# A change to a kernel

A Trainium2 kernel in Tile. Each change is traced through the code before it is run; then its result is given, and at the end why.

## The inputs

From the reference program:

~~~python
D_MODEL = 1024
BATCH = 1
SEQ = 2048
DEPTH = 1
N_META = 16
D_SSM = D_MODEL // 2
D_POOL = D_MODEL - D_SSM
SSM_GROUP = 16
SSM_GROUPS = D_SSM // SSM_GROUP
SSM_STATE = 64
POOL_WINDOWS = (2, 4, 8, 16)
POOL_GROUPS = len(POOL_WINDOWS)
POOL_GROUP_DIM = D_POOL // POOL_GROUPS
D_FF = ((8 * D_MODEL // 3 + 255) // 256) * 256
STEP_MIN = 1e-3
STEP_MAX = 1e-1
EPS = 1e-6
_first_inputs = first_inputs
_narrow_inputs = first_inputs
CHUNK = 64
D_MIX = D_MODEL
D_ATT = D_MIX // 2
N_ATT_HEADS = 8
ATT_HEAD_DIM = D_ATT // N_ATT_HEADS
LEFT_CHUNKS = 8
BAND = (LEFT_CHUNKS + 1) * CHUNK
REL_CLIP = 128
D_GLA_V = D_MIX - D_ATT
N_GLA_HEADS = 4
D_GLA_K = D_GLA_V // 2
GLA_HEAD_K = D_GLA_K // N_GLA_HEADS
GLA_HEAD_V = D_GLA_V // N_GLA_HEADS
GLA_LOW_RANK = 16
GLA_TAU = 16.0
D_PLE = 256
LN_EPS = 1e-5
RMS_EPS = 1e-6
DEEPNORM_ALPHA = (2.0 * DEPTH) ** 0.25
DEEPNORM_BETA = (8.0 * DEPTH) ** -0.25
D_IN_PROJ = 4 * D_ATT + 2 * D_GLA_K + 2 * D_GLA_V + GLA_LOW_RANK
def setup_inputs(seed=0):
    out = dict(first_inputs(seed))
    for name, value in second_inputs(seed + 1).items():
        if name != "x":
            out[name + "_2"] = value
    return out
def setup_inputs(seed=0):
    import zlib
    import numpy as np
    out = dict(_drawn_inputs(seed))
    spreads = {}
    factors = {}
    for name, (base, spread) in spreads.items():
        noise = np.random.default_rng([zlib.crc32(name.encode()), seed]).standard_normal(out[name].shape)
        drawn = base * np.exp(spread * noise) if base else spread * noise
        out[name] = __import__('jax').numpy.asarray(drawn.astype(out[name].dtype))
    for name, factor in factors.items():
        out[name] = (out[name] * factor).astype(out[name].dtype)
    return out
~~~

## The kernel

This version passes the check below. Parts that the changes do not touch are left out, as marked.

~~~python
from contextlib import ExitStack
import concourse.bass as bass
import concourse.tile as tile
from concourse import mybir
F32 = mybir.dt.float32
F32R = mybir.dt.float32r
I32 = mybir.dt.int32
AF = mybir.ActivationFunctionType
ALU = mybir.AluOpType
PSUM = bass.MemoryType.PSUM
D = 1024
KT = 8
S = 2048
# ... lines 14 to 17 left out
NB = 384
T = 8
NCH = L // T
NCR = S // T
# ... lines 22 to 24 left out
NFF = 22
# ... lines 26 to 30 left out
class Build:
# ... lines 32 to 35 left out
    def tt(self, o, x, y, op, eng=None):
        return (eng or self.dve).tensor_tensor(out=o, in0=x, in1=y, op=op)
    def ts(self, o, x, s1, op0, s2=None, op1=None, eng=None):
        kw = {} if op1 is None else {"op1": op1}
        (eng or self.dve).tensor_scalar(out=o, in0=x, scalar1=s1, scalar2=s2, op0=op0, **kw)
    def stt(self, o, x, s, y, op0, op1):
        return self.dve.scalar_tensor_tensor(out=o, in0=x, scalar=s, in1=y, op0=op0, op1=op1)
    def fn(self, o, x, func, **kw):
        return self.act.activation(out=o, in_=x, func=func, **kw)
    def load(self, o, i):
        self.nc.sync.dma_start(out=o, in_=i)
    def store(self, o, i):
        self.nc.scalar.dma_start(out=o, in_=i)
    def rstd(self, p, ps, n, scale, eps, name, bufs=1, keep=None):
        v = (keep or p).tile([128, n], F32, tag=name, name=name, bufs=bufs)
        self.ts(v, ps, scale, ALU.mult, eps, ALU.add)
        return self.rsqrt(p, v, n)
    def rsqrt(self, p, v, n):
# ... lines 54 to 57 left out
        self.stt(t, t, -0.5, v, ALU.mult, ALU.mult)
        self.stt(v, t, 1.5, y, ALU.add, ALU.mult)
        return v
    def load_raw(self, wp, src, shape, keep=None, eng=None):
        if keep is not None and keep is self.fin:
            raw = keep.tile(shape, F32, tag=f"wr{shape[1]}", name="wr", bufs=1)
        else:
            raw = wp.tile(shape, F32, tag="wr", name="wr", bufs=2)
        self.load(raw, src)
        return raw, wp, shape, keep, eng
    def split_w(self, raw, wp, shape, keep=None, eng=None):
        if shape[1] == 2 and not keep:
            t = self.w2.tile([128, 2, 2, 128], F32R, tag="w2", name="w2")
            hi, lo = t[:, 0], t[:, 1]
            self.fn(hi, raw, AF.Copy)
            self.tt(lo, raw, hi.bitcast(F32), ALU.subtract, eng=eng or self.pool)
            return hi, lo
        bufs, n = wp.bufs, ""
        if keep:
            bufs, n = 5, str(shape[1])
        with ExitStack() as ctx:
            if keep is not None and keep is self.fin:
                for i in self.last:
                    ctx.enter_context(self.tc.issue_after(i.ins))
            return self.split_in(raw, keep or wp, shape, bufs, n, eng)
    def split_in(self, raw, p, shape, bufs, n, eng):
        hi = p.tile(shape, F32R, tag="wh" + n, name="wh", bufs=bufs)
        self.fn(hi, raw, AF.Copy)
        lo = p.tile(shape, F32R, tag="wl" + n, name="wl", bufs=bufs)
        self.tt(lo, raw, hi.bitcast(F32), ALU.subtract, eng=eng or self.pool)
        return hi, lo
    def load_w(self, *d, **k):
        return self.split_w(*self.load_raw(*d, **k))
    def weights(self, stage):
        a, sh = self.a, [128, KT, 128]
        if stage == "out":
            for _ in range(3):
                for m in range(8):
# ... lines 96 to 106 stand in the diff
                        yield a[src][m], sh, None, None
                else:
                    for i in range(4):
                        yield a[src][i // 2, i % 2], [128, 4, n], None, None
        def gate(m, keep=None):
            yield a["w_ple_gate_2"][m], sh, keep, self.dve if m % 2 else None
            yield a["w_ple_2"][m], [128, 2, 128], keep, self.dve
        for b in range(4):
            for m in range(8):
                yield a["w_out_2"][m], sh, None, self.dve if m % 2 else None
                if b == 3 and m >= 3:
                    yield from gate(m, self.fin)
            for m in range(8 if b < 3 else 3):
                yield from gate(m)
    def get_w(self, ahead=1):
        def more():
            d = next(self.w_all, None)
            if d is not None:
                self.w_raw.append(self.load_raw(self.wp, *d))
            return bool(self.w_raw)
        while len(self.w_next) < 1 + ahead and (self.w_raw or more()):
            self.w_next.append(self.split_w(*self.w_raw.pop(0)))
        if not self.w_raw:
            more()
        return self.w_next.pop(0)
    def mm3(self, ps, hi, lo, xh, xl, first=True, last=True):
        n = len(hi)
        for k in range(n):
            self.pe.matmul(ps, lhsT=hi[k], rhs=xh[k], start=(first and k == 0), stop=False)
            self.pe.matmul(ps, lhsT=hi[k], rhs=xl[k], start=False, stop=False)
            self.pe.matmul(ps, lhsT=lo[k], rhs=xh[k], start=False, stop=(last and k == n - 1))
    def tree(self, p, sq, n, eng, tag):
        t4 = p.tile([128, 4, n], F32, tag=tag + "4", name="t4")
        eng.tensor_tensor(out=t4, in0=sq[:, 0:4], in1=sq[:, 4:8], op=ALU.add)
        eng.tensor_tensor(out=t4[:, 0:2], in0=t4[:, 0:2], in1=t4[:, 2:4], op=ALU.add)
        t1 = p.tile([128, n], F32, tag=tag + "1", name="t1")
        eng.tensor_tensor(out=t1, in0=t4[:, 0], in1=t4[:, 1], op=ALU.add)
        return t1
    def run(self):
        tc, a = self.tc, self.a
        with ExitStack() as ctx:
# ... lines 148 to 154 stand in the diff
                                    ("gg_d", [512, S], F32), ("gv_d", [S, 528], F32), ("mix_d", [D, S], F32)):
                setattr(self, name, dram.tile(shape, dt, name=name))
            const = self.const = ctx.enter_context(tc.tile_pool(name="const", bufs=1))
            self.vec = {}
            self.phase_mix()
            self.phase_main()
    def setup(self):
        const, a = self.const, self.a
        for names, n in ((("norm2_g", "final_norm_g", "ln_in_g_2", "ln_in_b_2", "ln_g_2", "ln_b_2", "b_ple_gate_2"), KT),
                         (("ssm_norm_g", "pool_norm_g", "gla_norm_g_2"), 4)):
# ... lines 165 to 167 left out
    def phase_mix(self):
        tc, a = self.tc, self.a
        g1 = self.vec["norm1_g"] = self.const.tile([128, KT], F32, name="v_norm1_g")
# ... lines 171 to 180 left out
        with ExitStack() as ctx:
            sp = self.sp = ctx.enter_context(tc.tile_pool(name="ssm", bufs=1))
            psx = self.psx = ctx.enter_context(tc.tile_pool(name="psx", bufs=2, space=PSUM))
            xp = ctx.enter_context(tc.tile_pool(name="xa", bufs=1, side="right"))
            wp = self.wpa = ctx.enter_context(tc.tile_pool(name="wpa", bufs=4, side="right"))
# ... lines 186 to 189 left out
            with tc.tile_pool(name="sst", bufs=1) as self.st_:
                ws = []
                for b in range(NBLK):
                    if b == 0:
                        ws = [self.load_w(wp, a["w_in"][0], [128, KT, 128])]
                    xh, xl = self.mix_load(b, xp)
                    self.mix_square(b, xp)
                    if b == 0:
                        ws += [self.load_w(wp, a["w_in"][m], [128, KT, 128], eng=self.dve) for m in range(1, 4)]
# ... lines 199 to 217 left out
            todo, n, prev = [], 0, None
            for b in range(NBLK):
                xh, xl = self.mix_load(b, xp)
# ... lines 221 to 275 left out
        self.same = self.sr.tile([128, T, 16], F32, name="same", bufs=1)
# ... lines 277 to 282 left out
        ps = self.psx.tile([128, NCR], F32, tag="y", name="yst")
        self.pe.matmul(ps, lhsT=self.same.rearrange("p a b -> p (a b)"), rhs=self.yacc, start=True, stop=True)
# ... lines 285 to 298 left out
    def mix_load(self, b, xp):
# ... lines 300 to 303 left out
        for q in range(4):
            raw = xp.tile([128, 2, NB], F32, tag="xraw", name="xraw", bufs=3)[:, :, 0:n]
            self.load(raw, xv[:, 2 * q:2 * q + 2, t0:t0 + n])
            hi = xp.tile([128, 2, NB], F32R, tag="xh", name="xh", bufs=6)
            lo = xp.tile([128, 2, NB], F32R, tag="xl", name="xl", bufs=6)
            for i in range(2):
                k = 2 * q + i
                h, l_ = hi[:, i, 0:n], lo[:, i, 0:n]
# ... lines 312 to 325 left out
        tiles = self.tiles_of(b)
# ... lines 327 to 331 left out
        ps = psa.tile([128, NB], F32, tag="acc", name="r1_ps")
# ... lines 333 to 338 left out
    def mix_u(self, b, m, w, xh, xl, xp, psa):
        hi, lo = w
        t0, n = BLOCKS[b]
        ps = psa.tile([128, NB], F32, tag="acc", name="acc")[:, 0:n]
# ... lines 343 to 351 left out
    def mix_v(self, i, c, ws, xh, xl, xp, psa):
        n = c.stop - c.start
        ps = psa.tile([128, 512], F32, tag="acc", name="acc")
        for k in range(KT):
            j = 4 * (k % 2)
            hi, lo = (w[:, j:j + 4].rearrange("p a b -> p (a b)") for w in ws[k // 2])
# ... lines 358 to 363 left out
    def mix_pool(self, i, vt, prev, xp, psa):
        ps = psa.tile([128, 4, 128], F32, tag="acc", name="band_ps")
# ... lines 366 to 380 left out
        sq = self.wpa.tile([128, KT, 128], F32, tag="wr", name="vsq", bufs=2)[:, 0:4]
# ... lines 382 to 392 left out
    def ssm_params(self):
        sp, a = self.sp, self.a
        tt, ts, stt = self.tt, self.ts, self.stt
        def pt(name, shape=None):
            return sp.tile(shape or [128, G], F32, name=name)
        def tmp(name, shape=None, bufs=1):
            return self.st_.tile(shape or [128, G], F32, tag="tmp_" + name, name="tmp_" + name, bufs=bufs)
# ... lines 400 to 510 left out
        for _ in range(3):
# ... lines 512 to 566 left out
    def sl(self, name, shape, bufs=2):
# ... lines 568 to 570 left out
        tt, pool, dve = self.tt, self.pool, self.dve
# ... lines 572 to 588 left out
        ps = psx.tile([128, GB, 128], F32, tag="y", name="m1t_ps")
# ... lines 590 to 593 left out
        ps = psx.tile([16, GB, 128], F32, tag="y", name="k_ps")
# ... lines 595 to 625 left out
    def ssm_run(self, bt):
        psx, tt, pool = self.psx, self.tt, self.pool
        def tl(name, shape, bufs=2):
# ... lines 629 to 635 left out
        for g in range(GB):
# ... lines 637 to 663 left out
            sq = self.yacc if gi == 0 else tl("th", [128, NCR])
# ... lines 665 to 670 left out
    def split(self, o_hi, o_lo, x, eng=None):
        self.fn(o_hi, x, AF.Copy)
        self.tt(o_lo, x, o_hi.bitcast(F32), ALU.subtract, eng=eng or self.pool)
    def add_sq(self, s, x, first, eng=None):
        if first:
            self.fn(s, x, AF.Square)
            return
        t = self.tmp("sq", 2)
        self.fn(t, x, AF.Square)
        self.tt(s, s, t, ALU.add, eng=eng or self.pool)
    def total(self, s, psp=None, tag="st", bufs=1):
        if psp is None and self.ffn:
            tag, bufs = "ps", 8
        ps = (psp or self.ps).tile([128, 512], F32, tag=tag, name="st", bufs=bufs)
        hi = self.tp.tile([128, 512], F32R, tag="sq", name="sq", bufs=2)
        self.tot_n += 1
        lo = self.tp.tile([128, 512], F32R, tag="rr" if self.fp is not None and self.tot_n % 2 else "rs_t", name="sl")
        self.fn(hi, s, AF.Copy)
        self.tt(lo, s, hi.bitcast(F32), ALU.subtract)
        self.pe.matmul(ps, lhsT=self.ones_r, rhs=hi, start=True, stop=False)
        self.pe.matmul(ps, lhsT=self.ones_r, rhs=lo, start=False, stop=True)
        return ps
    def phase_main(self):
        tc = self.tc
        self.tot_n, self.credit, self.rate, self.fill, self.todo, self.ev_n = 0, 0.0, 0.0, [], [], 0
        self.bg, self.ffn, self.slot_n, self.r2_todo = [], False, 0, []
        self.fp = self.fin = None
        with ExitStack() as ctx:
            x0 = ctx.enter_context(tc.tile_pool(name="xring0", bufs=16, side="right"))
            self.tp = ctx.enter_context(tc.tile_pool(name="tmp", bufs=1, side="right"))
            self.wp = ctx.enter_context(tc.tile_pool(name="wring", bufs=2, side="right"))
# ... lines 702 to 704 left out
            self.ts(self.g2s, self.vec["ssm_norm_g"], 0.5, ALU.mult)
            self.hb = self.tp.tile([128, KT], F32, name="hb")
            self.ts(self.hb, self.vec["b_ple_gate_2"], 0.5, ALU.mult)
            self.r2, self.acc = {}, {}
            self.w_all, self.w_raw, self.w_next = self.weights("out"), [], []
            with tc.tile_pool(name="ffn", bufs=1) as self.fp:
                self.xr.append(self.fp)
                with tc.tile_pool(name="psf", bufs=8, space=PSUM) as self.ps:
                    self.ffn = True
                    self.w_next.append(self.get_w(0))
                    self.xm = {b: [None] * KT for b in range(4)}
                    for part in (1, 0):
                        ins = [self.mix_in(b, part) for b in (0, 1)]
                        self.bg = ins
                        self.run_bg()
                        if part:
                            start = self.mix_start()
                    self.bg = [self.mix_in(b, part) for b in (2, 3) for part in (1, 0)]
                    self.mix_out((0, 1), start)
                    self.run_bg()
                    self.bg = [self.gu_in(0)]
                    self.mix_out((2,), steps=(4, 6))
# ... lines 727 to 733 stand in the diff
                            self.bg = [self.gu_in(1)]
                        else:
# ... lines 736 to 742 stand in the diff
                    self.ffn = False
                self.xr.pop()
            self.fp = None
            self.w2 = ctx.enter_context(tc.tile_pool(name="w2", bufs=1))
            self.ps_p = ctx.enter_context(tc.tile_pool(name="psp", bufs=2, space=PSUM))
            self.ps_v = ctx.enter_context(tc.tile_pool(name="psv", bufs=2, space=PSUM))
            with tc.tile_pool(name="att", bufs=1) as self.ap_, tc.tile_pool(name="gla", bufs=1) as self.gp, \
                    tc.tile_pool(name="pss", bufs=1, space=PSUM) as self.ps_s, \
                    tc.tile_pool(name="pst", bufs=2, space=PSUM) as self.ps_t:
# ... lines 752 to 757 left out
                self.stage, self.rate = 0, 2.0
                self.proj_half(0, 1, xs)
                xs = self.proj_in(1)
                self.stage, self.rate = 1, 3.0
                self.proj_half(1, 0, xs)
                self.stage = 2
                self.proj_half(1, 1, xs)
                self.stage, self.rate = 3, 2.4
# ... lines 766 to 770 left out
            with tc.tile_pool(name="fin", bufs=1) as self.fin, tc.tile_pool(name="psn", bufs=2, space=PSUM) as self.ps_n:
                self.out_block(3, xin)
    def x1(self, name, at=None):
        if self.ffn and at is None:
# ... lines 775 to 778 left out
        p = self.xr[self.x_n % 36 >= 16 if at is None else at]
        self.x_n += 1
        return p.tile([128, 512], F32R, tag="x", name=name)
    def xtile(self, at=None):
        return self.x1("xh", at), self.x1("xl", at)
    def tmp(self, tag, bufs=1, name=None):
        return self.tp.tile([128, 512], F32, tag=tag, name=name or tag, bufs=bufs)
    def bg_step(self, n=1):
        while n and self.bg:
            if next(self.bg[0], None) is None:
                self.bg.pop(0)
            else:
                n -= 1
    def run_bg(self):
        while self.bg:
            self.bg_step()
    def halves(self, x, f, eng=None):
        self.fn(x[0], f, AF.Copy)
        self.tt(x[1], f, x[0].bitcast(F32), ALU.subtract, eng=eng)
    def mix_in(self, b, part):
# ... lines 799 to 801 left out
        r = self.tmp("s", 2)
# ... lines 803 to 806 left out
        for k in range(4):
            x = self.xtile()
            raw, f = self.tmp("raw", 4), self.tmp("t", 2)
            if part:
                self.load(raw, self.yp_d[k * 128:(k + 1) * 128, t0:t0 + 512])
                self.stt(f, raw, self.vec["pool_norm_g"][:, k:k + 1], r, ALU.mult, ALU.mult)
            else:
                self.load(by_t(raw), self.ys_d[k, :, :, t0 // T:t0 // T + 64].rearrange("t p c -> p t c"))
                self.stt(by_c(f), raw.rearrange("p (t c) -> p c t", t=T), self.g2s[:, k:k + 1],
                         r.rearrange("p (t c) -> p c t", t=T), ALU.mult, ALU.mult)
            self.halves(x, f, self.pool if k % 2 else None)
# ... lines 818 to 820 left out
    def mix_mm(self, ps, w, b, part):
        ks = range(4 * part, 4 * part + 4)
        x = self.xm[b]
        self.mm3(ps, [w[0][:, k] for k in ks], [w[1][:, k] for k in ks], [x[k][0] for k in ks], [x[k][1] for k in ks],
                 first=part == 1, last=part == 0)
    def mix_ps(self):
        return self.ps.tile([128, 512], F32, tag="ps", name="mo", bufs=8)
    def mix_start(self):
        out = []
        for m in range(2):
            w = self.get_w(0 if m else 1)
            pss = [self.mix_ps() for _ in range(2)]
            for i in range(2):
                self.mix_mm(pss[i], w, i, 1)
            out.append((w, pss))
        return out
# ... lines 837 to 843 stand in the diff
                for part in (1, 0)[m < len(start):]:
                    self.mix_mm(pss[i], w, b, part)
                c = slice(b * 512, b * 512 + 512)
                xr, h = self.tmp("raw", 4), self.tmp("t", 2)
                self.load(xr, a["x"][m * 128:(m + 1) * 128, NMETA + c.start:NMETA + c.stop])
                self.tt(h, pss[i], xr, ALU.add)
                self.store(self.h1_d[m * 128:(m + 1) * 128, c], h)
                self.add_sq(ss[i], h, m == 0)
            if m == 2:
                for x in before:
                    self.mix_r2(*x)
            if (m or not start) and m in steps:
                self.bg_step()
        self.r2_todo = list(zip(bs, ss))
        if last:
            self.gu_prime()
            for _ in self.gw_steps:
                pass
    def mix_r2(self, b, ss):
        r = self.rstd(self.tp, self.total(ss), 512, 1.0 / D, EPS, "rr")
        self.store(self.r2_d[b:b + 1], r[0:1])
    def gu_in(self, half):
        r = []
        for i in range(2):
            t = self.fp.tile([128, 512], F32, tag="st2", name="r2", bufs=2)
            self.load(t, self.r2_d[2 * half + i:2 * half + i + 1].to_broadcast([128, 512]))
            r.append(t)
        self.xg = {p: [] for p in (1, 2, 6, 5, 7, 3, 4)}
        g = self.vec["norm2_g"]
        def fetch(k):
# ... lines 874 to 880 stand in the diff
        four = fetch(0)
        yield 1
        for k in range(4):
            for f, kk, i in four:
                self.stt(f, f, g[:, kk:kk + 1], r[i], ALU.mult, ALU.mult)
            b11, b12, b21, b22 = (f[0] for f in four)
            t1 = self.fp.tile([128, 512], F32, tag="ls", name="t1", bufs=3)
            self.tt(t1, b12, b11, ALU.subtract)
            self.tt(b12, b22, b12, ALU.subtract)
# ... lines 890 to 892 left out
            self.halves(x[1], b11)
            self.halves(x[2], b21)
            self.tt(b11, b22, t1, ALU.subtract)
            self.halves(x[6], b11, self.pool)
            self.halves(x[5], t1)
            self.halves(x[7], b12)
            self.halves(x[3], b22, self.pool)
            self.tt(b21, b21, b11, ALU.subtract)
            self.halves(x[4], b21)
            for p in x:
                self.xg[p].append(x[p])
            if k < 3:
                four = fetch(k + 1)
            yield 1
    def gu_load(self, j, up):
        if up:
            t = self.fp.tile([128, KT, 128], F32, tag="wru", name="wru", bufs=2)
        else:
            t = self.wp.tile([128, KT, 128], F32, tag="wr", name="wr", bufs=2)
        self.load(t, self.a["w_up" if up else "w_gate"][j])
# ... lines 913 to 918 stand in the diff
            w[p] = (h[:, lo4], l_[:, lo4])
            if q:
                w[q] = (h[:, hi4], l_[:, hi4])
        put(1, 2, *self.split_in(rg, self.wp, [128, KT, 128], 2, "", None))
# ... lines 923 to 930 stand in the diff
        self.tt(s2, ru[:, hi4], ru[:, lo4], ALU.subtract)
        th = self.fp.tile([128, 4, 128], F32R, tag="wth", name="wth", bufs=1)
        tl = self.fp.tile([128, 4, 128], F32R, tag="wtl", name="wtl", bufs=1)
        self.halves((th, tl), s2)
        put(6, None, th, tl)
        self.tt(rg[:, lo4], rg[:, lo4], s2, ALU.add)
        self.tt(rg[:, hi4], rg[:, hi4], s2, ALU.subtract)
        yield 1
        sh = self.fp.tile([128, KT, 128], F32R, tag="wsh", name="wsh", bufs=1)
        sl = self.fp.tile([128, KT, 128], F32R, tag="wsl", name="wsl", bufs=1)
        self.halves((sh, sl), rg)
        put(5, 3, sh, sl)
        yield 1
# ... lines 944 to 949 stand in the diff
    def gu_half(self, half):
        def product(ps, p, first, last):
            hi, lo = w[p]
            x = self.xg[p]
            ks = range(4)
            for k in ks:
                for n, (l_, r_) in enumerate(((hi, 0), (hi, 1), (lo, 0))):
                    self.pe.matmul(ps, lhsT=l_[:, k], rhs=x[k][r_], start=(first and k == n == 0),
                                   stop=(k == 3 and n == 2), skip_group_check=True)
        def bank(name):
            return self.ps.tile([128, 512], F32, tag="ps", name=name, bufs=8)
        def gated(g):
            th = self.tmp("raw", 4)
# ... lines 963 to 974 stand in the diff
            s1 = self.tmp("t", 2)
            self.fn(s1, pa, AF.Copy)
            product(pb, 2, True, True)
            self.tt(s1, pb, s1, ALU.add)
            h0 = gated(s1)
# ... lines 980 to 990 stand in the diff
            pc = bank("pc")
            product(pc, 5, True, False)
            p5 = self.tmp("raw", 4)
            self.fn(p5, pc, AF.Copy)
            next(nw, None)
            product(pa, 7, False, False)
            self.tt(p5, pa, p5, ALU.add)
            product(pc, 3, False, True)
# ... lines 999 to 1089 stand in the diff
    def proj_in_steps(self):
        self.ffn, self.x_n, self.xs1 = False, 20, []
        self.ffn = True
        for i in range(2):
            xs = []
            for k in range(KT):
                n = 20 + i * 16 + 2 * k
                xs += self.load_x(self.h2_d, slice(i * 512, i * 512 + 512), k + 1, k, int(n % 36 >= 16))
                yield 1
            self.xs1.append(xs)
    def norm(self, b):
        vec = self.vec
        gf = vec["final_norm_g"]
        c = slice(b * 512, b * 512 + 512)
        sq, sz, kept = self.stats[b % 2]
        def tiles(k):
            out = []
            for i in range(k, min(k + 2, KT)):
                if kept:
                    out.append((i, kept[i]))
                    continue
                t = self.fp.tile([128, 512], F32, tag="nh", name="nh", bufs=2)
# ... lines 1112 to 1118 stand in the diff
        r = self.rstd(self.tp, self.total(sq), 512, 1.0 / D, EPS, "ls", 3, self.fp)
        ts = tiles(0)
        yield 1
        sv = self.tmp("s", 2)
        for k in range(0, KT, 2):
            for i, z in ts:
                self.stt(z, z, gf[:, i:i + 1], mt, ALU.mult, ALU.subtract)
                self.add_sq(sv, z, i == 0)
                if not kept:
                    self.store(self.h3_d[i * 128:(i + 1) * 128, c], z)
            ts = tiles(k + 2)
            yield 1
        ts = tiles(0)
        yield 1
        pv = self.total(sv)
        sr = self.tmp("s", 2)
        self.tt(sr, r, r, ALU.mult)
        self.tt(sr, sr, pv, ALU.mult)
        s = self.rstd(self.tp, sr, 512, 1.0 / D, LN_EPS, "ls", 3, self.fp)
        self.tt(s, s, r, ALU.mult)
        yield 1
        for k in range(0, KT, 2):
            for i, z in ts:
                self.stt(z, z, vec["ln_in_g_2"][:, i:i + 1], s, ALU.mult, ALU.mult)
                self.fn(z, z, AF.Identity, bias=vec["ln_in_b_2"][:, i:i + 1])
                self.store(self.h2_d[i * 128:(i + 1) * 128, c], z)
            ts = tiles(k + 2)
            yield 1
    def step(self):
        for g in self.todo.pop(0) if self.todo else ():
            next(g, None)
    def pump(self, n=1.0):
        self.credit = min(self.credit + n * self.rate, 3.0)
        while self.credit >= 1 and self.fill and self.fill[0][0] <= self.stage:
            self.credit -= 1
            self.advance()
    def advance(self):
        if next(self.fill[0][1], None) is None:
            self.fill.pop(0)
    def drain(self, block):
        while self.fill and not {("a", block), ("g", block)} <= self.made:
            self.advance()
    def both(self, x, nx, y, ny):
        c = 0
        while nx or ny:
            c += ny
            if nx and next(x, None) is None:
# ... lines 1166 to 1168 left out
            while c >= nx and ny:
                c -= nx
                if next(y, None) is None:
# ... lines 1172 to 1174 left out
                if not nx:
                    c = 0
    def mmp(self, ps, w, x):
        hi, lo = w
        for k in range(0, KT, 4):
            ks = range(k, k + 4)
            self.mm3(ps, [hi[:, j] for j in ks], [lo[:, j] for j in ks], [x[j][0] for j in ks], [x[j][1] for j in ks],
                     first=k == 0, last=k == 4)
            self.pump(0.5)
# ... lines 1184 to 1190 stand in the diff
            self.tt(x[1], raw, x[0].bitcast(F32), ALU.subtract)
            xs.append(x)
        return xs
    def proj_in(self, half):
        return [self.load_x(self.h2_d, slice(half * 1024 + i * 512, half * 1024 + i * 512 + 512)) for i in range(2)]
    def bank(self, n, name):
        if self.ffn:
            return self.ps.tile([128, 512], F32, tag="ps", name=name, bufs=8)[:, 0:n]
        return self.ps_p.tile([128, n], F32, tag="p", name=name)
    def evac(self):
        self.ev_n += 1
        if self.fp is not None:
            return self.slot([128, 512], F32, "ev")
        return self.tmp("s", 2) if self.ev_n % 4 < 2 else self.tmp("t", 2)
    def proj_half(self, half, part, xs):
        a = self.a
        t0 = half * 1024
        def tokens(src, n, done):
            for cb in range(2):
                ws = [self.get_w(), self.get_w(0)]
                for t in range(8):
                    pt = self.bank(n, "pv")
                    x = xs[t // 4]
                    c = slice((t % 4) * 128, (t % 4) * 128 + 128)
                    for k in range(KT):
                        whi, wlo = ws[k // 4]
                        xh, xl = x[k][0][:, c], x[k][1][:, c]
                        self.pe.matmul(pt, lhsT=xh, rhs=whi[:, k % 4], start=(k == 0), stop=False)
                        self.pe.matmul(pt, lhsT=xh, rhs=wlo[:, k % 4], start=False, stop=False)
                        self.pe.matmul(pt, lhsT=xl, rhs=whi[:, k % 4], start=False, stop=(k == KT - 1))
                    self.pump(0.5)
                    done(cb, t0 + t * 128, pt)
                    if half == part == 0:
                        self.bg_step()
        def put_v(cb, t, pt):
            o = self.evac().bitcast(F32R).rearrange("p (j e x d) -> p j e x d", j=2, e=2, x=2)
            pv = pt.rearrange("p (j e d) -> p j e d", j=2, e=2)
            for e in range(2):
                self.fn(o[:, :, e, e], pv[:, :, e], AF.Copy)
            for e in range(2):
                self.tt(o[:, :, e, 1 - e], pv[:, :, e], o[:, :, e, e].bitcast(F32), ALU.subtract)
            self.store(self.vh_d[t:t + 128, cb * 512:(cb + 1) * 512], o.rearrange("p j e x d -> p (j e x d)").bitcast(F32))
# ... lines 1233 to 1241 left out
        for dst, tiles, scale in ((("q", 4, -0.125), ("k", 4, 1.0)),
# ... lines 1243 to 1245 left out
            for m in range(tiles):
                w = self.get_w()
                for i in range(2):
# ... lines 1249 to 1251 left out
                    if dst in "qk":
                        hi, lo = (self.evac().bitcast(F32R) for _ in range(2))
# ... lines 1254 to 1266 left out
    def bias_table(self):
        for h in range(8):
            e, f = (self.fp.tile([128, 512], F32, tag="nh", name="e", bufs=2) for _ in range(2))
            self.load(e[:, 0:257], self.a["rel_rev"][:, h])
            self.ts(e[:, 0:257], e[:, 0:257], -1.0, ALU.mult)
            self.dve.tensor_copy(out=f, in_=e[:, 0:1].to_broadcast([128, 512]))
            c = self.eb_d[:, h * 768:(h + 1) * 768]
            self.store(c[:, 0:512], f)
            self.store(c[:, 512:768], e[:, 1:257])
            yield 1
# ... lines 1277 to 1351 left out
    def att_turn(self, cur, ch):
# ... lines 1353 to 1361 left out
        hi, lo = self.PT[0][ch], self.PT[1][ch]
        self.fn(hi[:, o], tp[:, o], AF.Copy)
        self.tt(lo[:, o], tp[:, o], hi[:, o].bitcast(F32), ALU.subtract)
    def att_out(self, cur):
# ... lines 1366 to 1376 left out
        hi, lo = slice(e * 64, e * 64 + 64), slice(64 - e * 64, 128 - e * 64)
        tmp = self.tmp("sq", 2)[:, 0:256]
# ... lines 1379 to 1417 left out
    def gla_part(self, nbs):
        units = [(2 * nb + b, hp) for nb in nbs for b in range(2) for hp in range(2)]
        nxt = self.gla_gates(*units[0])
        yield 1
        for n, (b, hp) in enumerate(units):
            u = self.gla_inputs(*nxt)
            yield 1
            for pr in range(2):
                x = self.gla_inner(u, pr)
                yield 1
                if pr == 0 and n + 1 < len(units):
                    nxt = self.gla_gates(*units[n + 1])
# ... lines 1430 to 1439 left out
        tl, tt = self.gl_tile, self.tt
# ... lines 1441 to 1458 left out
        self.fn(az, z, AF.Abs, bias=b)
        self.ts(mn, z, b, ALU.add, 0.0, ALU.min)
        self.fn(az, az, AF.Exp, scale=-1.0)
        self.fn(az, az, AF.Ln, bias=self.ones[:, 0:1])
# ... lines 1463 to 1466 left out
        self.fn(eL, Lc, AF.Exp, scale=1.0 / 16)
        self.fn(en, Lc, AF.Exp, scale=-1.0 / 16)
# ... lines 1469 to 1471 left out
        self.fn(ed, ed, AF.Exp, scale=1.0 / 16)
# ... lines 1473 to 1476 left out
        tl, tt = self.gl_tile, self.tt
# ... lines 1478 to 1485 left out
        tt(kp, k, eL, ALU.mult, eng=self.pool)
        tt(ed, k, ed, ALU.mult, eng=self.pool)
# ... lines 1488 to 1496 left out
        at, kt = self.attm[pr % 2], self.ktp[pr % 2]
# ... lines 1498 to 1506 left out
    def gla_outer(self, u, pr, hp, x):
        kn, kp, kd, dec, gv, O = u
        at, kt = x
# ... lines 1510 to 1516 left out
        for h in range(2):
            self.pe.matmul(op[:, h], lhsT=gv[:, pr, h * 128:(h + 1) * 128], rhs=at[:, h], start=(h == 0), stop=False,
                           skip_group_check=True)
# ... lines 1520 to 1531 left out
    def gla_norm(self, u, nb, hp):
        O = u[5]
        c0 = slice(nb * 256, (nb + 1) * 256)
        sq = self.tmp("sq", 2)
        self.fn(sq, O.rearrange("p a b -> p (a b)"), AF.Square)
        ps = self.total(sq, self.ps_v, "v", 2)
# ... lines 1538 to 1542 left out
        self.fn(gt, gg, AF.Tanh, scale=0.5)
# ... lines 1544 to 1555 left out
    def out_block(self, b, xin, nxt=None):
# ... lines 1557 to 1560 left out
        rr, xin, kept = [], None, []
# ... lines 1562 to 1583 left out
        for m in range(KT):
# ... lines 1585 to 1589 left out
            if m == 5 and nxt is not None:
                self.drain(nxt)
                xin = self.out_in(nxt, 0)
        n = self.out_norm(b, res)
        self.todo = [[n], [n], [n]]
# ... lines 1595 to 1611 left out
        self.last = ia, self.stt(r, th, 0.5, r, ALU.mult, ALU.add)
    def last_gates(self, c, rr, pp, ws):
        N = 256
        norms = []
        tiles = [self.x1("res", 0).bitcast(F32) for _ in range(KT)]
        for m in range(3):
            self.out_gate(m, self.get_w(), self.get_w(), rr, pp, tiles[m], slice(0, 512))
        for part in range(2):
            cs = slice(part * N, part * N + N)
            res = [t[:, cs] for t in tiles]
            sz = self.fin.tile([128, N], F32, tag="sz", name="sz", bufs=1)
# ... lines 1623 to 1636 left out
        for _ in range(2):
            next(norms[1], None)
    def last_norm(self, cols, h, pm, N, last):
# ... lines 1640 to 1643 left out
        for k in range(KT):
            self.tt(h[k], h[k], mz, ALU.subtract, eng=self.pool if k % 3 == 2 else self.dve)
            sq = p.tile([128, N], F32, tag="sq", name="sq", bufs=3)
# ... lines 1647 to 1663 left out
    def out_norm(self, b, h):
        vec = self.vec
        sz = self.tmp("s", 2)
# ... lines 1667 to 1669 left out
        ps = self.total(sz, self.ps_v, "v", 2)
# ... lines 1671 to 1676 left out
        ps = self.total(sv, self.ps_v, "v", 2)
# ... lines 1678 to 1683 left out
def layouts(i):
# ... lines 1685 to 1692 left out
    def w(m):
        K,N=m.shape
# ... lines 1695 to 1740 left out
~~~

## The check

Each version is built for the chip and then run in the instruction-level simulator with its race detector on. The run must end, and the outputs must be finite and agree with the reference within bounds. A version can fail by a data race, a semaphore race, a deadlock, NaN or inf, wrong values, a read of memory that it has not written, or a refusal by the build. The simulator fills memory that was never written with NaN and refuses most reads of bytes that still belong to an earlier tile. Tile gives a tile its slot at its first write; tiles of one tag take their slots in the order in which the code first writes them, while other ready work may be reordered; a deadlock over slots is found when the kernel is built.

## Change 1, to the kernel above

~~~diff
--- before.py
+++ after.py
@@ -96,11 +96,6 @@
                     yield a["w_out"][m], sh, None, None if m % 2 else self.dve
             return
         for _ in range(2):
-            for j in range(NFF):
-                yield a["w_down"][j], sh, None, None
-        if stage == "down0":
-            return
-        for _ in range(2):
             for src, n in (("w_av", 256), ("w_in_2", 16), ("w_gv", 264), ("w_in_2", 20)):
                 if src == "w_in_2":
                     for m in range(n - 16 and 16, n):
@@ -148,7 +143,7 @@
             dram = ctx.enter_context(tc.tile_pool(name="dram", bufs=1, space=bass.MemoryType.DRAM))
             for name, shape, dt in (("u_d", [4, T, 128, NCH], F32), ("yp_d", [512, S], F32), ("ys_d", [4, T, 128, NCR], F32),
                                     ("h1_d", [D, S], F32), ("h2_d", [D, S], F32), ("r2_d", [4, 512], F32), ("ryp_d", [1, S], F32), ("rys_d", [T, NCR], F32),
-                                    ("h3_d", [D, S], F32), ("hid_d", [4, NFF, 128, 2, 512], F32),
+                                    ("h3_d", [D, S], F32), ("hd_d", [2, 7, NFF // 2, 128, 512], F32), ("sd_d", [4, NFF // 2, 128, 512], F32),
                                     ("eb_d", [128, 8 * 768], F32), ("qh_d", [512, S], F32), ("ql_d", [512, S], F32),
                                     ("kh_d", [512, S], F32), ("kl_d", [512, S], F32), ("vh_d", [S, 1024], F32),
                                     ("ag_d", [512, S], F32), ("gq_d", [256, S], F32), ("gk_d", [256, S], F32),
@@ -727,7 +722,7 @@
                     self.mix_out((3,), steps=(1, 4), last=True)
                     self.run_bg()
                     for half in range(2):
-                        self.bg = [self.norm(0), self.norm(1)] if half else [self.bias_table()]
+                        self.bg = [self.norm(1), self.norm(0)] if half else [self.bias_table()]
                         self.gu_half(half)
                         self.run_bg()
                         if half == 0:
@@ -736,7 +731,7 @@
                             self.bg = [self.proj_in_steps()]
                         self.down(half)
                         self.run_bg()
-                    self.bg = [self.norm(2), self.norm(3)]
+                    self.bg = [self.norm(3), self.norm(2)]
                     xs = self.xs1
                     self.proj_half(0, 0, xs)
                     self.run_bg()
@@ -837,7 +832,8 @@
     def mix_out(self, bs, start=(), steps=range(8), last=False):
         a = self.a
         before, self.r2_todo = self.r2_todo, []
-        ss = [self.fp.tile([128, 512], F32, tag="hid" if bs[0] else "st2", name="ss", bufs=2) for _ in bs]
+        ss = [self.fp.tile([128, 512], F32, tag="st2" if len(bs) > 1 else "hc" if bs[0] == 2 else "hd",
+                           name="ss", bufs=len(bs)) for _ in bs]
         for m in range(8):
             w, pss = start[m] if m < len(start) else (self.get_w(), [self.mix_ps() for _ in bs])
             for i, b in enumerate(bs):
@@ -874,7 +870,7 @@
             out = []
             for n, (kk, i) in enumerate(((k, 0), (k, 1), (k + 4, 0), (k + 4, 1))):
                 t0 = half * 1024 + i * 512
-                f = self.tmp("s", 2) if n % 2 else self.fp.tile([128, 512], F32, tag="nh", name="nh", bufs=2)
+                f = self.tmp("t" if half else "s", 2) if n % 2 else self.fp.tile([128, 512], F32, tag="nh", name="nh", bufs=2)
                 self.load(f, self.h1_d[kk * 128:(kk + 1) * 128, t0:t0 + 512])
                 out.append((f, kk, i))
             return out
@@ -913,6 +909,8 @@
         return t
     def gu_w(self, j):
         rg, ru = self.gu_raws
+        nxt = self.gu_js[j + 1:j + 2]
+        j = self.gu_js[j]
         w = self.gw = {}
         lo4, hi4 = slice(0, 4), slice(4, 8)
         def put(p, q, h, l_):
@@ -923,8 +921,8 @@
         yield 1
         if ru is None:
             ru = self.gu_load(j, True)
-        if j + 1 < NFF:
-            self.gu_raws = [self.gu_load(j + 1, up) for up in (False, True)]
+        if nxt:
+            self.gu_raws = [self.gu_load(nxt[0], up) for up in (False, True)]
         self.tt(ru[:, lo4], rg[:, lo4], ru[:, lo4], ALU.subtract, eng=self.pool)
         yield 1
         s2 = self.tmp("sq", 2).rearrange("p (a b) -> p a b", a=4)
@@ -944,6 +942,7 @@
         put(7, 4, *self.split_in(ru, self.wp, [128, KT, 128], 2, "", None))
         yield 1
     def gu_prime(self):
+        self.gu_js = [i // 2 + i % 2 * (NFF // 2) for i in range(NFF)]
         self.gu_raws = [self.gu_load(0, False), None]
         self.gw_steps = self.gu_w(0)
         next(self.gw_steps)
@@ -963,12 +962,17 @@
             self.fn(th, g, AF.Tanh, scale=0.5)
             self.stt(th, th, 1.0, g, ALU.add, ALU.mult)
             return th
-        def put(i, h):
-            x = self.fp.tile([128, 2, 512], F32R, tag="hid", name="hid", bufs=2)
-            self.split(x[:, 0], x[:, 1], h)
-            self.store(self.hid_d[2 * half + i, j], x.bitcast(F32))
+        def keep(name):
+            return self.fp.tile([128, 512], F32, tag=name, name=name, bufs=1)
+        def less(o, x, y):
+            self.tt(o, x, y, ALU.subtract, eng=self.pool)
+        def put(p, x):
+            self.store(self.hd_d[half, p - 1, jj], x)
+        sums = iter(()) if half else self.down_sums()
         for j in range(NFF):
+            jj, late = j // 2, j % 2
             w = self.gw
+            next(sums, None)
             nw = self.gu_w(j + 1) if j + 1 < NFF else iter(())
             pa, pb = bank("pa"), bank("pb")
             product(pa, 1, True, False)
@@ -980,11 +984,10 @@
             next(nw, None)
             next(nw, None)
             if j == NFF - 1:
-                self.w_all = self.weights(f"down{half}")
-                self.w_next.append(self.get_w(0))
                 self.down_start(half)
-                self.fetch()
-                self.fetch()
+                self.dn_load()
+                self.dn_load()
+                self.dn_split()
             product(pa, 6, False, False)
             s2 = self.tmp("t", 2)
             self.fn(s2, pa, AF.Copy)
@@ -999,91 +1002,169 @@
             self.tt(s2, pc, s2, ALU.add)
             h1 = gated(s2)
             next(nw, None)
-            if j == NFF - 1:
-                self.fetch()
-                self.fetch()
-            self.tt(h1, h1, p5, ALU.mult)
-            put(1, h1)
+            if late:
+                self.tt(h1, h1, p5, ALU.mult)
+                put(3, h1)
+                less(hb, h1, hb)
+                put(7, hb)
+                less(hc, h1, hc)
+                put(6, hc)
+            else:
+                hb = keep("hb")
+                self.tt(hb, h1, p5, ALU.mult)
+            next(sums, None)
             if j == 0 and self.r2_todo:
                 self.mix_r2(*self.r2_todo.pop())
             if j % 2:
                 self.bg_step()
             product(pa, 4, False, True)
-            self.tt(h0, pa, h0, ALU.mult)
-            put(0, h0)
+            if late:
+                self.tt(h0, pa, h0, ALU.mult)
+                put(2, h0)
+                less(ha, h0, hc)
+                put(4, ha)
+            else:
+                ha, hc = keep("ha"), keep("hc")
+                self.tt(ha, pa, h0, ALU.mult)
+                put(1, ha)
+                less(hc, hb, ha)
+                put(5, hc)
             next(nw, None)
             self.bg_step()
     def slot(self, shape, dt, name):
-        tag, bufs = (("wru", 2), ("wru", 2), ("wsh", 1), ("wsl", 1), ("hid", 2), ("hid", 2))[self.slot_n % 6]
+        tag, bufs = (("wru", 2), ("wru", 2), ("wsh", 1), ("wsl", 1), ("hc", 1), ("hd", 1))[self.slot_n % 6]
         self.slot_n += 1
         return self.fp.tile(shape, dt, tag=tag, name=name, bufs=bufs)
+    SUMS = {5: 0, 7: 1, 3: 2, 6: 3}
+    def down_sums(self):
+        wd, h = self.a["w_down"], NFF // 2
+        def fetch(j, m):
+            t = self.fp.tile([128, 4, 128], F32, tag="ls", name="sd", bufs=3)
+            self.load(t[:, 0:2], wd[j][:, m::4])
+            self.load(t[:, 2:4], wd[j + h][:, m::4])
+            return t
+        todo = [(j, m) for j in range(h) for m in range(4)]
+        nxt = fetch(*todo[0])
+        for i, (j, m) in enumerate(todo):
+            t = nxt
+            if i + 1 < len(todo):
+                nxt = fetch(*todo[i + 1])
+            for o, x, y, op in ((1, 0, 1, ALU.subtract), (3, 3, 1, ALU.subtract), (0, 0, 3, ALU.add), (2, 2, 3, ALU.subtract)):
+                self.tt(t[:, o], t[:, x], t[:, y], op, eng=self.pool)
+            self.store(self.sd_d[:, j, :, m * 128:(m + 1) * 128].rearrange("s p c -> p s c"), t)
+            yield 1
     def down_start(self, half):
-        self.order = []
-        for b in (2 * half, 2 * half + 1):
-            self.order += [(b, j, None) for j in range(NFF)]
-            if b == 1:
-                self.order.append(None)
-            self.order += [(b, None, q) for q in range(4)]
-        self.got = []
-    def fetch(self):
-        if self.order and self.order[0] is None:
-            self.order.pop(0)
-            self.slot_n += 2
-        if self.order:
-            b, j, q = self.order.pop(0)
-            if q is None:
-                x = self.slot([128, 2, 512], F32R, "hin")
-                self.load(x.bitcast(F32), self.hid_d[b, j])
-            else:
-                x = self.slot([128, 2, 512], F32, "h1")
-                self.load(x, self.pair(self.h1_d, b, q))
-            self.got.append(x)
-    def pair(self, d, b, q):
-        return d[q * 256:(q + 1) * 256, b * 512:(b + 1) * 512].rearrange("(k p) t -> p k t", p=128)
+        self.dn_half, self.dn_l, self.dn_s, self.dn_raw, self.dn_ops = half, 0, 0, [], []
+        self.dn = [(p, j) for p in (1, 2, 6, 5, 7, 3, 4) for j in range(NFF // 2)]
+    def dn_load(self):
+        n = self.dn_l
+        if n == len(self.dn):
+            return
+        self.dn_l += 1
+        p, j = self.dn[n]
+        if n % 2 == 0:
+            self.dn_w = self.wp.tile([128, 2, 512], F32, tag="wr", name="wr", bufs=2)
+        w = self.dn_w[:, n % 2]
+        if p in self.SUMS:
+            self.load(w, self.sd_d[self.SUMS[p], j])
+        else:
+            c = 4 * (p == 4)
+            self.load(w, self.a["w_down"][j + (p != 1) * (NFF // 2)][:, c:c + 4].rearrange("p a b -> p (a b)"))
+        x = self.tmp("s", 2) if n < 2 else self.tmp("raw", 4)
+        self.load(x, self.hd_d[self.dn_half, p - 1, j])
+        self.dn_raw.append((w, x))
+    def dn_split(self):
+        if not self.dn_raw or self.dn_s == len(self.dn):
+            return
+        w, x = self.dn_raw.pop(0)
+        if self.dn_s % 3 == 1:
+            wh, wl, xh, xl = (self.fp.tile([128, 512], F32R, tag=t, name=t, bufs=1) for t in ("wth", "wtl", "hc", "hd"))
+        else:
+            h, l_ = (self.wp.tile([128, 2, 512], F32R, tag=t, name=t, bufs=2) for t in ("wh", "wl"))
+            wh, xh, wl, xl = h[:, 0], h[:, 1], l_[:, 0], l_[:, 1]
+        self.halves((wh, wl), w)
+        self.halves((xh, xl), x)
+        self.dn_s += 1
+        self.dn_ops.append((wh, wl, xh, xl))
     def down(self, half):
         gf = self.vec["final_norm_g"]
-        self.fetch()
-        self.stats = []
-        for i in range(2):
+        for _ in range(3):
+            self.dn_load()
+        self.dn_split()
+        pb, pa = ([self.ps.tile([128, 512], F32, tag="ps", name=n, bufs=8) for _ in range(4)] for n in ("pb", "pa"))
+        outs = [(i, m) for i, m0 in ((0, 0), (1, 4), (1, 0), (0, 4)) for m in range(m0, m0 + 4)]
+        h1, kept, sums, hold, post = [], [[None] * KT for _ in range(2)], {}, {}, []
+        def fetch():
+            if outs:
+                i, m = outs.pop(0)
+                if half:
+                    t = kept[i][m] = self.fp.tile([128, 512], F32, tag="x", name="h3", bufs=20)
+                else:
+                    t = self.fp.tile([128, 512], F32, tag=("ha", "hb")[m % 2], name="h3", bufs=1)
+                b = 2 * half + i
+                self.load(t, self.h1_d[m * 128:(m + 1) * 128, b * 512:(b + 1) * 512])
+                h1.append((t, i, m))
+        def out(x):
+            o, i, m = h1.pop(0)
             b = 2 * half + i
-            pss = []
-            for j in range(NFF):
-                x = self.got.pop(0)
-                hi, lo = self.get_w()
-                for m in range(KT):
-                    if j == 0:
-                        pss.append(self.ps.tile([128, 512], F32, tag="ps", name="dn", bufs=8))
-                    self.mm3(pss[m], [hi[:, m]], [lo[:, m]], [x[:, 0]], [x[:, 1]], first=j == 0, last=j == NFF - 1)
-                self.fetch()
-                if (j % 4 == 1 and not i) if half == 0 else i:
-                    self.bg_step()
-            if i and half == 0:
-                self.gu_prime()
-                next(self.gw_steps)
-                next(self.gw_steps)
-            kept = []
-            if i:
-                sq, sz = (self.fp.tile([128, 512], F32, tag="st2", name="st2", bufs=2) for _ in range(2))
+            self.stt(o, x, 0.5, o, ALU.mult, ALU.add)
+            first = i not in sums
+            if first:
+                sums[i] = [self.tmp("s", 2) if i == 0 else self.fp.tile([128, 512], F32, tag="st2", name="st2", bufs=2)
+                           for _ in range(2)]
+            sq, sz = sums[i]
+            self.add_sq(sq, o, first)
+            if first:
+                self.ts(sz, o, gf[:, m:m + 1], ALU.mult)
             else:
-                sq, sz = self.tmp("s", 2), self.tmp("s", 2)
-            for q in range(4):
-                x = self.got.pop(0)
-                for e in range(2):
-                    m = 2 * q + e
-                    o = x[:, e]
-                    if half:
-                        o = self.fp.tile([128, 512], F32, tag="x", name="h3", bufs=20)
-                        kept.append(o)
-                    self.stt(o, pss[m], 0.5, x[:, e], ALU.mult, ALU.add)
-                    self.add_sq(sq, o, m == 0)
-                    if m:
-                        self.stt(sz, o, gf[:, m:m + 1], sz, ALU.mult, ALU.add)
-                    else:
-                        self.ts(sz, o, gf[:, 0:1], ALU.mult)
-                if not half:
-                    self.store(self.pair(self.h3_d, b, q), x)
-                self.fetch()
-            self.stats.append((sq, sz, kept))
+                self.stt(sz, o, gf[:, m:m + 1], sz, ALU.mult, ALU.add)
+            if not half:
+                self.store(self.h3_d[m * 128:(m + 1) * 128, b * 512:(b + 1) * 512], o)
+            fetch()
+        def places(p):
+            two = [self.fp.tile([128, 2, 512], F32, tag=t, name="hold", bufs=n)
+                   for t, n in ((("wsh", 1), ("wsl", 1)) if p == 5 else (("wru", 2), ("wru", 2)))]
+            hold[p] = [t[:, e] for t in two for e in range(2)]
+        def done(p, m):
+            ps = (pa if p in (1, 6, 7, 4) else pb)[m]
+            if p in (1, 6, 5):
+                if m == 0:
+                    places(p)
+                self.fn(hold[p][m], ps, AF.Copy)
+            elif p == 4:
+                out(ps)
+            else:
+                x = hold[{2: 1, 7: 5, 3: 6}[p]][m]
+                self.tt(x, ps, x, ALU.add)
+                out(x)
+        for _ in range(2):
+            fetch()
+        for n, (p, j) in enumerate(self.dn):
+            self.dn_split()
+            self.dn_load()
+            wh, wl, xh, xl = self.dn_ops.pop(0)
+            ps = pa if p in (1, 6, 7, 4) else pb
+            for m in range(4):
+                c = slice(m * 128, m * 128 + 128)
+                for i, (l_, r_) in enumerate(((wh, xh), (wh, xl), (wl, xh))):
+                    self.pe.matmul(ps[m], lhsT=l_[:, c], rhs=r_, start=(p in (1, 2, 5) and j == i == 0),
+                                   stop=(j == NFF // 2 - 1 and i == 2), skip_group_check=True)
+            if post:
+                done(*post.pop(0))
+            if j == NFF // 2 - 1:
+                post += [(p, m) for m in range(4)]
+            if n % 4 == 1:
+                self.bg_step()
+            if n == 75:
+                if half:
+                    self.w_all = self.weights("proj")
+                    self.w_next.append(self.get_w(0))
+                else:
+                    self.gu_prime()
+                    next(self.gw_steps)
+        while post:
+            done(*post.pop(0))
+        self.stats = [(*sums[i], kept[i] if half else []) for i in range(2)]
         if half == 0:
             for _ in self.gw_steps:
                 pass
@@ -1112,7 +1193,7 @@
                 self.load(t, self.h3_d[i * 128:(i + 1) * 128, c])
                 out.append((i, t))
             return out
-        for _ in range(3 if b % 2 == 0 else 0):
+        if b % 2:
             yield 1
         mt = self.fp.tile([128, 512], F32, tag="ls", name="mt", bufs=3)
         self.ts(mt, self.total(sz), 1.0 / D, ALU.mult)
@@ -1184,7 +1265,7 @@
     def load_x(self, src, cols, n=KT, k0=0, at=None):
         xs = []
         for k in range(k0, n):
-            raw = self.tmp("raw", 4)
+            raw = self.fp.tile([128, 512], F32, tag="nh", name="nh", bufs=2) if self.ffn else self.tmp("raw", 4)
             self.load(raw, src[k * 128:(k + 1) * 128, cols])
             x = self.xtile(at)
             self.fn(x[0], raw, AF.Copy)
~~~

### Trace

1. Inventory, in diff order.
- `weights`: the `w_down` stream is removed.
- DRAM: `hid_d` becomes `hd_d` [2,7,11,128,512], plus `sd_d` [4,11,128,512].
- `phase_main`: norm order becomes 1,0 and 3,2.
- `mix_out`: `ss` goes to tags `st2`, `hc` or `hd`.
- `gu_in`: scratch tag is `t` for half 1.
- `gu_w`/`gu_prime`: tile order comes through `gu_js`.
- `gu_half`: tiles `ha`, `hb`, `hc`, seven operands stored, `down_sums` stepped.
- `slot`: `hid` is replaced by `hc`, `hd`.
- `down_sums`, `down_start`, `dn_load`, `dn_split`, `down`: a seven-product down projection on banks `pa`, `pb`.
- `norm`: the three yields for even b become one for odd b.
- `load_x`: raw comes from `nh` during ffn.

2. Order of hidden tiles. `gu_js` is 0,11,1,12,…,10,21. At j=0, jj=0 and late=0; at j=11, jj=5 and late=1 with tile 16; at j=21, jj=10 and tile 21. `nxt` is empty at the last, so no load runs past the end. The pairing (jj, 11+jj) matches `wd[j]` and `wd[j + h]`.

3. Are the B operands right? Early: `put(1, ha)` is B11, hb is B12, `less(hc, hb, ha)` is T1=B12−B11, stored as 5. Late: h1=B22 stored as 3; hb=B22−B12 stored as 7; hc=B22−T1 stored as 6; h0=B21 stored as 2; ha=B21−T2 stored as 4. All seven slabs get 11 writes per half.

4. Are the A sums right? t0..t3 start as A11, A21, A12, A22. The four ops give t1=A11−A21, t3=A22−t1=A21+A22−A11, t0=A11+t3=A21+A22, t2=A12−t3. `SUMS` sends 5→0, 7→1, 3→2, 6→3, which is S1, S3, S4, S2. The generator has 44 items and `next(sums, None)` runs twice for 22 trips, so all 44 stores are traced before `down(0)`. Two of three `ls` slots are live at once, and GpSimd touches SBUF only.

5. Banks in `down`. Product order is 1(pa),2(pb),6(pa),5(pb),7(pa),3(pb),4(pa), 4+4=8 banks. `start` holds at p=1,2,5 with j=i=0. Outputs: P1+P2=C11; P1+P6+P7+P5=C22; P1+P6+P5+P3=C12; P1+P6+P7+P4=C21. `outs` lists (0,0..3),(1,4..7),(1,0..3),(0,4..7), the same order. `done` runs one bank per trip during the next product, which uses the other four banks; the next user of a bank set comes 11 trips later. Each m owns its bank, so one clear of the written bits cannot hit another group, in keeping with the Trainium skill's "PSUM — Partial Sum Buffer".

6. Space. `hid` was 2×4 KiB; `ha`,`hb`,`hc`,`hd` are 4×2 KiB. The `hold` tiles are 4 KiB in `wru`, `wsh`, `wsl`, whose tiles are 4 KiB already. No growth in these tags.

7. `ss` slots. Block 2's `ss` in `hc` is read at m==2 of `mix_out((3,))`, before `hc` is kept at j=0. Block 3's in `hd` is read at j=0 through `self.r2_todo.pop()`; the next `hd` writer is in `dn_split`. These close.

8. Does tag `st2` collide in `down(0)`? `gu_in(1)` takes both slots at n=1 and runs six steps, n=1,5,9,13,17,21. `sums[1]` takes `st2` at `done(7,0)`, about n=55. The earlier tiles are finished by then, so this closes.

9. Tag `s` in `down(0)`. The two x tiles from `tmp("s", 2) if n < 2` are split at once. The first `out` is i=0 at p=2 (n=22), so `self.tmp("s", 2) if i == 0` takes both `s` slots for `sums[0]`; later `sums[1]` takes `st2`. `gu_in(1)` now uses `t`, so nothing else wants `s` here. At the end `self.stats = [(*sums[i], ...)]`: stats[0] occupies both `s` slots, stats[1] both `st2` slots.

10. Who frees those `s` slots? The only readers are `self.total(sz)` and `self.total(sq)` in a norm with `self.stats[b % 2]` = stats[0], thus b even. The queue is now `[self.norm(1), self.norm(0)]`, and `bg_step` only starts the second generator when the first is exhausted. norm(1) yields once, computes `mt` and `r` from `st2`, then does `sv = self.tmp("s", 2)`. Its first write is `add_sq(sv, z, True)`, a Square activation, which needs a free `s` slot. Both are held by stats[0], which norm(0) reads only after all of norm(1) in the code.

11. Can reordering rescue it by running norm(0)'s totals early? `total` writes `hi` in tag `sq` (2 slots). norm(1) itself writes `sq` tiles for z at i=1..7, and each is released only by `self.tt(s, s, t, ALU.add)`, which reads `sv`. Two such tiles fill the tag and cannot be released while `sv` has no slot. Tiles of one tag are first written in code order, so norm(0)'s `hi` stands behind them. The circle is: `sv` → release of stats[0] → norm(0)'s `hi` → `sq` slots → adds into `sv`. Nothing outside it breaks it.

12. Was the circle absent before? There norm(0) came first: it read the two `s` tiles before asking for `sv`, and norm(1) then read `st2`. The swap of order without swapping which block gets `s` creates it. The same shape recurs in half 1 with `[self.norm(3), self.norm(2)]`.

13. Remaining places. `load_x` with `nh` is a two-slot load-and-split and adds no held tile of its own. At n==75 `gu_prime` loads `wr` after all 77 `dn` operands have been issued, since loads run ahead of use. `hold[6]` in `wru` is consumed around n=66–69, before `gu_load(j, True)`. None of these fails sooner.

14. Weighing. The arithmetic, banks and DRAM slabs hold, and no operand looks illegal. The `s` circle is met on every schedule, and a slot deadlock is found while the kernel is built, before any value is computed. The forecast is a deadlock at norm(1)'s `sv`.

Verdict before the run: it deadlocks (chance of passing: 5 in 100).

### Result

The version deadlocked.

~~~text
DeadlockException: Deadlock detected!
Tile h3_14899 (needed by I-14900, InstDMACopy from kernel.py::46) is waiting for a slot of tag 'x' of pool 'ffn' (bufs=20); all of that tag's slots are held by xh_10091, xh_10093, xh_10095, xh_10097, xh_10099, xh_10101, xh_10103, xh_10224, xh_10226, xh_10228, xl_10092, xl_10094, xl_10096, xl_10098, xl_10100, xl_10102, xl_10104, xl_10225, xl_10227, xl_10229.
Tile s_11920 (needed by I-11922, InstActivation from kernel.py::44) is waiting for a slot of tag 's' (without tag= or offset=, a tile's tag is its name) of pool 'tmp' (bufs=2); all of that tag's slots are held by s_10277, s_10278.
Tile nh_12078 (needed by I-12079, InstDMACopy from kernel.py::46) is waiting for a slot of tag 'nh' (without tag= or offset=, a tile's tag is its name) of pool 'ffn' (bufs=2); all of that tag's slots are held by nh_11896, nh_11931.
Tile wr_12279 (needed by I-12280, InstDMACopy from kernel.py::46) is waiting for a slot of tag 'wr' (without tag= or offset=, a tile's tag is its name) of pool 'wring' (bufs=2); all of that tag's slots are held by wr_11969, wr_12118.
Tile sq_12074 (needed by I-12075, InstActivation from kernel.py::44) is waiting for a slot of tag 'sq' (without tag= or offset=, a tile's tag is its name) of pool 'tmp' (bufs=2); all of that tag's slots are held by sq_11925, sq_12069.
Tile wru_12281 (needed by I-12282, InstDMACopy from kernel.py::46) is waiting for a slot of tag 'wru' (without tag= or offset=, a tile's tag is its name) of pool 'ffn' (bufs=2); all of that tag's slots are held by wru_11971, wru_12120.
Tile wh_12374 (needed by I-12375, InstActivation from kernel.py::44) is waiting for a slot of tag 'wh' (without tag= or offset=, a tile's tag is its name) of pool 'wring' (bufs=2); all of that tag's slots are held by wh_12229, wh_12275.
If the tiles on a line above must be live at the same time, raise bufs= for their tag or give some of them another tag.
[cut]
~~~

## Trying a fix

Steps 9 to 12 found this: `s_11920` is `sv` of `norm(1)`, and `s_10277`, `s_10278` are `sums[0]`. The line with `if i == 0` set it off. A repair can give tag `s` to block 1, whose norm now runs first, keeping the changed queue order.

~~~diff
--- before.py
+++ after.py
@@ -1111,5 +1111,5 @@
             first = i not in sums
             if first:
-                sums[i] = [self.tmp("s", 2) if i == 0 else self.fp.tile([128, 512], F32, tag="st2", name="st2", bufs=2)
+                sums[i] = [self.tmp("s", 2) if i else self.fp.tile([128, 512], F32, tag="st2", name="st2", bufs=2)
                            for _ in range(2)]
             sq, sz = sums[i]
~~~

`norm(1)` and `norm(3)` now read the `s` pair before `sv` asks for a slot, and `norm(0)` and `norm(2)` read `st2`. The new risk is earlier use of `st2`: `sums[0]` starts at n=22, while `gu_in(1)` last reads its `r2` tiles in the step at n=21, so it closes. Both halves are mended at once. A second fault in `down(1)` or in the projection, hidden so far, is the main doubt. Chance of passing: 77 in 100.

The patched version passed the check.

The pass confirms that giving block 1 tag `s` and block 0 tag `st2` lets the build order both halves and that the values hold; the patched version was not run on a chip. The patch cures the fault for the check. It keeps the seven products and the new norm order, and it gives up only the later start in `st2`, now n=22 and no longer n=55. No other place shows the same slip. Tag `s` for block 1 is one repair and not the only possible one, since the message itself names more slots or another tag. The line with `if i == 0` was at fault only together with the new queue order.

## Why change 1 failed

A slot frees only after its tile's last reader, and tiles of one tag are first written in code order. The second rule is stated under the check; the first is how Tile releases a tile, after all its accesses. So when a tile waits for a slot of a full tag, and every read that would free one can only come after work that needs the waiting tile, no slot is ever freed.

Before the change these lines were safe because `norm(0)` ran first: it read the sums that lay in tag `s` before its own `sv` asked for a slot there.

On a chip. The build stops while the instructions are being ordered, so no program exists and nothing reaches a chip.

The trace in hindsight. The forecast before the run was right. Steps 9 to 12 decided it, and they hold.

`gu_in(1)` yields six times, n=1 to 21, and its last reads of the `st2` tiles are traced at n=21. `done(2, 0)` falls at n=22, so `st2` is free for block 0's sums in the patched version.

The message's lines on `s` and `sq` agree with steps 10 and 11, though it does not show `norm(0)`'s `hi`. The lines on `nh`, `x`, `wr`, `wru` and `wh` are likely consequences.

The repeat in half 1, named in step 12, was not shown by the failing build; the patched version removes it by the same line. Its pass also bears out, for the check, the trace's findings on the sums, the banks and tag `st2`.

To carry over. When a change swaps the order in which consumers run, check which slots each one's inputs hold: where those inputs fill a tag, a consumer that asks for a new tile of it deadlocks if the reads that would free a slot can only come after that consumer's own waiting work.
